# A change to a kernel

A Trainium2 kernel in raw Bass. Each change is traced through the code before it is run; then its result is given, and at the end why.

## The inputs

From the reference program:

~~~python
D_MODEL = 2048
BATCH = 1
SEQ = 512
DEPTH = 1
DEC_BATCH = 8
DEC_SEQ = 8
PAST_LEN = 512
PAGE_SIZE = 128
H_RET = 8
DK_RET = 128
DV_RET = 256
RET_CHUNK = 128
H_SB = 8
D_SB = 128
SB_BLOCK = 128
SB_BIAS_INIT = -8.0
ROPE_BASE = 10000.0
EPS_RMS = 1e-6
EPS_GN = 1e-5
W_RET_QK = H_RET * DK_RET
W_RET_V = H_RET * DV_RET
W_SB = H_SB * D_SB
SPLITS = (W_RET_QK, W_RET_QK, W_RET_V, W_RET_V, W_SB, W_SB, W_SB, W_SB, D_MODEL, D_MODEL)
IN_COLS = 2 * W_RET_QK + 2 * W_RET_V + 4 * W_SB + 2 * D_MODEL
kernel_name = 'retention_stickbreaking_gated_hybrid_step'
_drawn_inputs = setup_inputs
def setup_inputs(seed: int = 0) -> dict:
    key = jax.random.key(seed)
    ks = jax.random.split(key, 14)
    n_pages = PAST_LEN // PAGE_SIZE
    n_used = DEC_BATCH * n_pages
    n_pool = n_used + n_used // 4
    f32 = jnp.float32
    x_prompt = jax.random.normal(ks[0], (BATCH, SEQ, D_MODEL), f32)
    x_sample = jax.random.normal(ks[1], (DEC_BATCH, DEC_SEQ, D_MODEL), f32)
    state_ret = 0.5 * jax.random.normal(ks[2], (DEPTH, DEC_BATCH, H_RET, DK_RET, DV_RET), f32)
    cache_sb_k = jax.random.normal(ks[3], (DEPTH, n_pool, PAGE_SIZE, H_SB, D_SB), f32)
    cache_sb_v = jax.random.normal(ks[4], (DEPTH, n_pool, PAGE_SIZE, H_SB, D_SB), f32)
    page_table = jax.random.permutation(ks[5], n_pool)[:n_used].reshape(DEC_BATCH, n_pages).astype(jnp.int32)
    norm_gain = 1.0 + 0.01 * jax.random.normal(ks[6], (DEPTH, D_MODEL), f32)
    w_in = jax.random.normal(ks[7], (DEPTH, D_MODEL, IN_COLS), f32) * D_MODEL ** -0.5
    sb_bias = SB_BIAS_INIT + 0.1 * jax.random.normal(ks[13], (DEPTH, H_SB), f32)
    ret_gn_gain = 1.0 + 0.01 * jax.random.normal(ks[8], (DEPTH, W_RET_V), f32)
    w_ret_proj = jax.random.normal(ks[9], (DEPTH, W_RET_V, D_MODEL), f32) * W_RET_V ** -0.5
    w_sb_proj = jax.random.normal(ks[10], (DEPTH, W_SB, D_MODEL), f32) * W_SB ** -0.5
    w_out = jax.random.normal(ks[11], (DEPTH, D_MODEL, D_MODEL), f32) * D_MODEL ** -0.5
    final_norm_gain = 1.0 + 0.01 * jax.random.normal(ks[12], (D_MODEL,), f32)
    return {'x_prompt': x_prompt, 'x_sample': x_sample, 'state_ret': state_ret,
            'cache_sb_k': cache_sb_k, 'cache_sb_v': cache_sb_v, 'page_table': page_table,
            'norm_gain': norm_gain, 'w_in': w_in, 'sb_bias': sb_bias, 'ret_gn_gain': ret_gn_gain,
            'w_ret_proj': w_ret_proj, 'w_sb_proj': w_sb_proj, 'w_out': w_out,
            'final_norm_gain': final_norm_gain}
def setup_inputs(seed=0):
    import zlib
    import numpy as np
    out = dict(_drawn_inputs(seed))
    spreads = {}
    factors = {'cache_sb_k': 8.0,
     'cache_sb_v': 8.0,
     'norm_gain': 3.785,
     'sb_bias': 8.0,
     'ret_gn_gain': 8.0,
     'w_sb_proj': 8.0,
     'final_norm_gain': 5.807}
    for name, (base, spread) in spreads.items():
        noise = np.random.default_rng([zlib.crc32(name.encode()), seed]).standard_normal(out[name].shape)
        drawn = base * np.exp(spread * noise) if base else spread * noise
        out[name] = __import__('jax').numpy.asarray(drawn.astype(out[name].dtype))
    for name, factor in factors.items():
        out[name] = (out[name] * factor).astype(out[name].dtype)
    return out
~~~

## The kernel

This version passes the check below. Parts that the changes do not touch are left out, as marked.

~~~python
from contextlib import ExitStack
import numpy as np
import concourse.bass as bass
from concourse import mybir
F32 = mybir.dt.float32
F32R = mybir.dt.float32r
I32 = mybir.dt.int32
ALU = mybir.AluOpType
ACT = mybir.ActivationFunctionType
P = 128
D_MODEL = 2048
SEQ = 512
NB, TS = 8, 8
NS = NB * TS
T = SEQ + NS
HALF = T // 2
H = 8
D = 128
DV = 256
PAGES = 4
KT = D_MODEL // P
# ... lines 22 to 24 left out
SCALE = float(D) ** -0.5
EPS_RMS, EPS_GN = 1e-6, 1e-5
BIG = 1e38
NO = -1e30
# ... lines 29 to 35 stand in the diff
def per(loads, act0=0, act1=0, dve0=0, dve1=0, **more):
    out = {k: v * (loads // 2) for k, v in _W.items()}
    return out | {"acc_act0": act0, "acc_act1": act1, "acc_dve0": dve0, "acc_dve1": dve1,
                  "acc_read0": act0 + dve0, "acc_read1": act1 + dve1} | more
PER_SB = {k: 2 * v for k, v in _PAIR.items()} | dict(
    z_act0=6, z_act1=1, z_act2=1, z_act3=5, z_dve1=5, z_dve2=5, z_dve3=4, z_read0=6, z_read1=6, z_read2=6, z_read3=9,
    qs=1, zq_ready=2, o_ev=1, lh_done=3, ll_done=3, w_ln=4, l_raw=4, l_ready=4, x_raw=4, x_ready=4, a_ready=4,
    kn=2, vn=2, k_out=32, v_out=32, br=1, b_out=16, gate_raw=1, ln_made=1, sig_made=1,
# ... lines 44 to 52 stand in the diff
        self.eng, self.sems, self.n, self.loop = eng, sems, {}, None
    def value(self, name):
        n = self.n.get(name, 0)
        if self.loop is None:
            return n
        i, first, each, _ = self.loop
        return i * each.get(name, 0) + (n - first * each.get(name, 0))
    def take(self, name, k=1):
        self.n[name] = self.n.get(name, 0) + k
        self.eng.wait_ge(self.sems[name], self.value(name))
# ... lines 63 to 69 left out
    def past(self, name, k):
        v = self.value(name) + k
        if not (isinstance(v, int) and v <= 0):
            self.eng.wait_ge(self.sems[name], v)
    def settle(self):
        self.eng.sem_inc(self.sems["settled"], 1)
    def skip(self, name, k=1):
        self.n[name] = self.n.get(name, 0) + k
    def enter(self, i, first, each):
        self.loop = (i, first, each, dict(self.n))
    def leave(self, turns):
        _, _, each, before = self.loop
        for name, n in self.n.items():
            one = n - before.get(name, 0)
# ... lines 84 to 86 left out
def build(nc, x_prompt, x_sample, state_ret, cache_k, cache_v, page_table, norm_gain, w_in, sb_bias, gn_gain,
# ... lines 88 to 90 left out
    with ctx:
# ... lines 92 to 95 left out
        S = {n: ctx.enter_context(nc.semaphore(n)) for n in names}
        top = [1152]
        def sb(name, shape, dt=F32, at=None):
            size = int(np.prod(shape[1:])) * 4
            if at is None:
                at = top[0]
                top[0] = at + (size + 31) // 32 * 32
            return nc.alloc_sbuf_tensor_at(name, list(shape), dt, offset=at), at + (size + 31) // 32 * 32
        x_at = top[0]
        XH, _ = sb("XH", [P, KT, T], F32R)
        XL, _ = sb("XL", [P, KT, T], F32R)
        t_at = top[0]
        TH, tl_at = sb("TH", [P, 3, 8, HALF], F32R)
        TL, _ = sb("TL", [P, 3, 8, HALF], F32R)
        raw_at = top[0]
        RAW, _ = sb("RAW", [P, 5, 8, P])
        HI, _ = sb("HI", [P, 3, 8, P], F32R)
        LO, _ = sb("LO", [P, 3, 8, P], F32R)
        IDENT, _ = sb("IDENT", [P, P])
        SBB, _ = sb("SBB", [P, H])
        BIAS, _ = sb("BIAS", [P, 1])
        PT, _ = sb("PT", [1, NB * PAGES], I32)
        SSQ, _ = sb("SSQ", [P, 8])
        RSTD, _ = sb("RSTD", [P, 8])
        ws = top[0]
        XN, _ = sb("XN", [P, 5, D_MODEL], at=t_at)
        JUNK, _ = sb("JUNK", [P, D_MODEL], at=raw_at + 2 * 4096)
        QK_, at = sb("QK_", [P, 2, T], at=ws)
        VG, at = sb("VG", [P, 2, T], at=at)
        KN, _ = sb("KN", [P, 5, P], at=at)
        GS_T, _ = sb("GS_T", [P, 2, T], at=at)
        LH, at = sb("LH", [P, ZS0], F32R, at=at)
        NGB, _ = sb("NGB", [P, D_MODEL], at=at)
        RLR, _ = sb("RLR", [P, 8, T], at=at)
        RLB, _ = sb("RLB", [P, 8, T], F32R, at=at)
        KV, at = sb("KV", [P, NB, 4 * P], at=at)
        UO, _ = sb("UO", [P, 2, P], at=at)
        OV, _ = sb("OV", [P, 2, P], at=at)
        ZQ, at = sb("ZQ", [P, 4 * P], at=at)
        RHB, _ = sb("RHB", [P, 8, T], F32R, at=at)
        T1R, _ = sb("T1R", [P, 8, HALF], at=at)
        NGR, _ = sb("NGR", [1, D_MODEL], at=at)
        ZZ, at = sb("ZZ", [P, ZW + 24], at=at)
        LO_, _ = sb("LO_", [P, ZS0], F32R, at=at)
        LL, at = sb("LL", [P, ZW], at=at)
        VN, at = sb("VN", [P, 5, P], at=at)
        QS, at = sb("QS", [P, NS + 24], at=at)
        MATSR, at = sb("MATSR", [P, 2, P], F32R, at=at)
        GG, at = sb("GG", [P, T], at=at)
# ... lines 145 to 147 left out
        TLR, _ = sb("TLR", [P, 3, 8, HALF], at=tl_at)
        RQK, at = sb("RQK", [P, 2, T], at=ws)
        RT, at = sb("RT", [P, 2, T], at=at)
        RG, at = sb("RG", [P, 2, T], at=at)
        r_at = at
        RCS, at = sb("RCS", [P, 2, T], at=at)
# ... lines 154 to 179 stand in the diff
        MQH, at = sb("MQH", [P, 3, 8, HALF], F32R, at=t_at)
        MQL, at = sb("MQL", [P, 3, 8, HALF], F32R, at=at)
        assert at <= raw_at, at
        MGI, at = sb("MGI", [P, 2, 3, T], at=ws)
        assert at <= r_at, at
        TRAW, at = sb("TRAW", [P, 4, 8, HALF], at=r_at)
        assert at <= 229344, at
        TTH, at = sb("TTH", [P, 4, 8, HALF], F32R, at=x_at)
        TTL, at = sb("TTL", [P, 4, 8, HALF], F32R, at=at)
        assert at <= t_at, at
        YA, at = sb("YA", [P, 2, T], at=ws)
        YB, at = sb("YB", [P, 2, T], at=at)
        HH, at = sb("HH", [P, 5, D_MODEL], at=at)
        assert at <= 229344, at
        GT, _ = sb("GT", [P, 2, T], at=t_at + 50688)
        F2, at = sb("F2", [P, 2, 2 * P], at=r_at + KT * T * 4)
        SQ, at = sb("SQ", [P, 5, 8], at=at)
        assert at <= 229344, at
        ACC = [ctx.enter_context(nc.psum_tensor(f"ACC{s}", [P, 2, 512], F32)) for s in range(2)]
        Z = [ctx.enter_context(nc.psum_tensor(f"Z{s}", [P, 512], F32)) for s in range(4)]
        def acc(s):
            return ACC[s][:, :, 0:HALF]
        def one(ap):
            return ap.rearrange("p (o n) -> p o n", o=1)
        def two(ap):
            return ap.rearrange("p (a b) -> p a b", a=2)
        BANK = [ACC[0][:, 0, 0:HALF], ACC[0][:, 1, 0:HALF], ACC[1][:, 0, 0:HALF], ACC[1][:, 1, 0:HALF]]
        PAIRS = 2 * (H - 1) + 8 + 3 * H + 8
        SRC, SLOT, INTO = (2, 4, 3, 2, 1, 0, 4), (2, 0, 1, 2, 0, 1, 0), (0, 1, 2, 3, 0, 2, 3)
# ... lines 209 to 218 left out
        def _(sp):
            t = Tally(sp, S)
            rot = [0]
# ... lines 222 to 237 left out
            sp.dma_start(SBB[:], sb_bias[0:1, :].broadcast_to([P, H])).then_inc(S["vecs"], 16)
# ... lines 239 to 242 left out
            def keys(h, b):
# ... lines 244 to 298 left out
            def branch_out(h):
                t.take("br")
                t.settle()
                sp.dma_start(d_b[bass.ds(h - 1, 1)].rearrange("o p n -> p (o n)"), GG[:, :]).then_inc(S["b_out"], 16)
# ... lines 303 to 527 left out
        def _(pe):
# ... lines 529 to 555 left out
            def transpose(out, in_):
                return pe.transpose(out, in_, IDENT[0:in_.shape[0], 0:in_.shape[0]])
            def tokens_back(n):
                rows = P if n < 4 else NS
# ... lines 560 to 597 left out
            def product(n, oper=OPER, hook=None):
                xh, xl = oper[n]
                to, w = BANK[INTO[n]], SLOT[n]
# ... lines 601 to 664 left out
            def sb_attention(q):
# ... lines 666 to 682 left out
                if q == 1:
# ... lines 684 to 688 left out
                    mm.then_inc(S["z_dve2"], 1)
                    t.room("z_read3")
                    t.settle()
                    transpose(Z[3][0:NS, P:2 * P], VG[:, 0, SEQ:T]).then_inc(S["z_dve3"], 1)
# ... lines 693 to 695 left out
                if q == 4:
# ... lines 697 to 700 left out
                    suffix(0, 0, [1, 2, 3]).then_inc(S["z_dve2"], 1)
                    group_back()
                if q == 5:
                    t.room("z_read2")
                    suffix(1, 0, [2, 3]).then_inc(S["z_dve2"], 1)
                if q == 6:
                    t.room("z_read2")
                    suffix(2, 0, [3])
                    suffix(3, 256, []).then_inc(S["z_dve2"], 1)
# ... lines 710 to 713 left out
                if q == 9:
# ... lines 715 to 719 left out
                    mm.then_inc(S["z_dve2"], 1)
                if q == 9:
# ... lines 722 to 731 left out
                    pe.matmul(Z[3][0:NS, 256:256 + NS], UPPER[0:NS, 0:NS], ln, start=True, stop=True)\
                        .then_inc(S["z_dve3"], 1)
                if q == 11:
# ... lines 735 to 746 left out
                    mm.then_inc(S["z_dve3"], 1)
                if q == 12:
# ... lines 749 to 752 left out
                    mm.then_inc(S["z_dve3"], 1)
            def new_keys():
# ... lines 755 to 757 left out
                mm.then_inc(S["z_act0"], 1)
                t.room("z_read1")
                t.settle()
                transpose(Z[1][0:NS, 0:P], QK_[:, 1, SEQ:T]).then_inc(S["z_dve1"], 1)
# ... lines 762 to 797 left out
            with pe.Fori(1, 4) as i:
                t.enter(i, 1, PER_PSB)
                for p in range(4):
                    unit(RHB, RLB, 0, "act", units=1)
# ... lines 802 to 808 stand in the diff
                for c in (2 * g, 2 * g + 1):
                    o = Z[g][:, (c % 2) * DV:(c % 2 + 1) * DV]
                    mm = pe.matmul(o, PR[:, c, :], RVN[:, c, :], start=True, stop=c == 0)
# ... lines 812 to 836 stand in the diff
                    t.take("on", 4)
                t.room(f"z_read{g}")
                for c in range(4):
                    mm = transpose(Z[g][:, c * P:(c + 1) * P], ON[:, c, g * P:(g + 1) * P])
                mm.then_inc(S[f"z_dve{g}"], 1)
# ... lines 842 to 857 stand in the diff
                for g, z in ((0, 2), (1, 1)):
                    t.room(f"z_read{z}")
# ... lines 860 to 870 stand in the diff
                for c in range(4):
                    mm = pe.matmul(Z[0][:, c * P:(c + 1) * P], RQK[:, 1, c * P:(c + 1) * P],
                                   RQK[:, 0, c * P:(c + 1) * P], start=True, stop=True)
                mm.then_inc(S["z_dve0"], 1)
                t.room("z_read1")
                for c in range(4):
                    mm = transpose(Z[1][:, c * P:(c + 1) * P], RQK[:, 1, c * P:(c + 1) * P])
# ... lines 878 to 888 stand in the diff
                        mm = pe.matmul(Z[z][:, (c % 2) * DV:(c % 2 + 1) * DV], KD[:, c, :], RVN[:, c, :],
                                       start=True, stop=True)
                    mm.then_inc(S[f"z_dve{z}"], 1)
# ... lines 892 to 897 stand in the diff
                    chunk_states()
            def head(attend):
                for u in range(3):
# ... lines 901 to 932 left out
            def back(k, src):
# ... lines 934 to 940 left out
                transpose(Z[2 + k][0:NS, 0:P], src[:, k, SEQ:T]).then_inc(S[f"z_dve{2 + k}"], 1)
# ... lines 942 to 971 left out
            for pos, n in enumerate(LAST):
                xh, xl = OPER_M[n]
                to, w = BANK[0 if pos == 6 else INTO[n]], SLOT[pos]
# ... lines 975 to 1000 left out
        def _(act):
            t = Tally(act, S)
            splits = [0]
            def split():
# ... lines 1005 to 1010 left out
                act.activation(HI[:, s // 2, s % 2 * QK:(s % 2 + 1) * QK, :], RAW[:, r, (n % 2) * QK:(n % 2 + 1) * QK, :],
                               ACT.Copy).then_inc(S[f"hi_full{s}"], 1)
            act.preload_act_table_set("natural_log_exp_and_others")
            for n in range(6):
                if n < 5:
                    rows = P if n < 4 else NS
# ... lines 1017 to 1027 left out
                if n >= 1:
                    m = n - 1
                    rows = P if m < 4 else NS
# ... lines 1031 to 1111 left out
            def sb_attention(n, a):
# ... lines 1113 to 1134 left out
                if n == 5:
# ... lines 1136 to 1142 left out
                    act.activation(GG[:, :], GG[:, :], ACT.Ln, bias=1.0).then_inc(S["ln_made"], 1)
# ... lines 1144 to 1149 left out
                if n == 8:
# ... lines 1151 to 1153 left out
                    act.activation(GG[:, :], GG[:, :], ACT.Exp).then_inc(S["sig_made"], 1)
# ... lines 1155 to 1163 left out
            def new_keys():
# ... lines 1165 to 1167 left out
                act.drain().then_inc(S["z_read0"], 1)
            def x_high(to, raw, k):
                act.wait_ge(S["t_raw"], k)
                act.activation(to, raw, ACT.Copy).then_inc(S["rh_done"], 1)
# ... lines 1172 to 1214 left out
            def branch_high(k):
                act.activation(RHB[:, k:k + 2, :], RLR[:, k:k + 2, :], ACT.Copy).then_inc(S["rh_done"], 1)
# ... lines 1217 to 1233 left out
            for k in range(16):
# ... lines 1235 to 1246 left out
                act.activation(two(MO[:, s, :]), acc(s), ACT.Copy).then_inc(S["m_ready"], 1)
                act.drain().then_inc(S[f"acc_read{s}"], 1)
            def rstd(lo, hi_):
# ... lines 1250 to 1255 left out
                for c in range(lo, hi_):
                    act.activation(NM5[:, c:c + 1], NM5[:, c:c + 1], ACT.Copy, scale=RS5[:, c:c + 1])
                act.drain()
            def apply_norm(lo, hi_, g):
                rstd(lo, hi_)
                for c in range(lo, hi_):
# ... lines 1262 to 1286 stand in the diff
                if n == 8:
                    t.past("comb", 0)
                    t.settle()
# ... lines 1290 to 1312 stand in the diff
                        if a is None and u in (0, 2):
                            t.take(f"g_out{u // 2}", 16)
                        if a is not None and u == 0:
                            t.take("qd")
                        if a is not None and u == 1:
                            t.take("s_out", 16)
# ... lines 1319 to 1366 left out
            def r_high(k):
                act.activation(XH[:, k:k + 2, :], RRAW[:, k:k + 2, :], ACT.Copy).then_inc(S["rh_done"], 1)
# ... lines 1369 to 1396 left out
            def late_high(c0):
                t.take("t_ready")
                act.activation(MQH[:, 1:3, bass.ds(c0, 1), :].rearrange("p a k n -> p a (k n)"), two(MGI[:, 1, 0, :]),
                               ACT.Copy).then_inc(S["rh_done"], 1)
            def t_high(j, lo_, hi_, raws):
                act.wait_ge(S["t_made"], raws)
                act.activation(TTH[:, j, lo_:hi_, :], TRAW[:, j, lo_:hi_, :], ACT.Copy).then_inc(S["rh_done"], 1)
# ... lines 1404 to 1421 left out
            def squares(k, lo_, hi_, spare):
                for n in range(lo_, hi_):
                    rows = P if n < 4 else NS
# ... lines 1425 to 1435 left out
            def scaled(n):
                act.activation(HH[:, n, :], HH[:, n, :], ACT.Copy, scale=RSTD[:, n:n + 1]).then_inc(S["y_act"], 1)
# ... lines 1438 to 1465 left out
        def _(dve):
# ... lines 1467 to 1478 left out
            def scale_rows(n):
                rows = P if n < 4 else NS
# ... lines 1481 to 1489 left out
            for n in range(5):
                rows = P if n < 4 else NS
# ... lines 1492 to 1511 left out
                dve.tensor_tensor(dst[:, 1, 0:HALF], dst[:, 1, 0:HALF], BANK[2], ALU.add).then_inc(S["comb"], 1)
                t.past("prod", 0)
                dve.tensor_tensor(dst[:, 0, HALF:T], dst[:, 0, HALF:T], BANK[3], ALU.add).then_inc(S["comb"], 1)
# ... lines 1515 to 1547 left out
                dve.tensor_tensor(dst[:, 0, HALF:T], dst[:, 0, 0:HALF], BANK[1], ALU.add).then_inc(S["comb"], 1)
# ... lines 1549 to 1552 left out
                dve.tensor_tensor(dst[:, 1, 0:HALF], dst[:, 0, HALF:T], BANK[2], ALU.add).then_inc(S["comb"], 1)
# ... lines 1554 to 1557 left out
                dve.tensor_tensor(dst[:, 1, HALF:T], dst[:, 1, 0:HALF], BANK[3], ALU.add).then_inc(S["comb"], 1)
                dve.tensor_tensor(dst[:, 0, HALF:T], dst[:, 0, HALF:T], BANK[3], ALU.add).then_inc(S["comb"], 1)
# ... lines 1560 to 1562 left out
                dve.tensor_tensor(dst[:, 0, 0:HALF], dst[:, 0, 0:HALF], BANK[0], ALU.add).then_inc(S["comb"], 1)
# ... lines 1564 to 1585 left out
                dve.tensor_copy(KV[:, b, :], Z[1][:, :]).then_inc(S["z_read1"], 1)
# ... lines 1587 to 1610 left out
            def sb_attention(n):
# ... lines 1612 to 1648 left out
                if n == 13:
                    t.take("z_dve3")
                    by_sample = "p (b t) -> p b t"
                    dve.tensor_tensor(GG[:, SEQ:T].rearrange(by_sample, b=NB),
                                      Z[3][:, 0:256].rearrange("p (b s) -> p b s", b=NB)[:, :, 0:TS],
                                      GG[:, SEQ:T].rearrange(by_sample, b=NB), ALU.mult).then_inc(S["br"], 1)
                    dve.drain().then_inc(S["z_read3"], 1)
# ... lines 1656 to 1727 left out
            def silu_parts(n):
                if n == 4:
                    argument(RT, RT, RG)
                if n == 6:
# ... lines 1732 to 1735 left out
                    dve.drain().then_inc(S["gain_used"], 1)
            def prompt_states():
# ... lines 1738 to 1742 left out
                dve.drain().then_inc(S["z_read1"], 1)
# ... lines 1744 to 1747 left out
                dve.scalar_tensor_tensor(SP_[:, 3, :], SP_[:, 2, :], TAB[:, T_GC:T_GC + 1], Z[2][:, DV:2 * DV],
                                         ALU.mult, ALU.add).then_inc(S["s_ready"], 1)
                dve.drain().then_inc(S["z_read2"], 1)
            def normalise(lo_, hi_, zb):
                for c in range(lo_, hi_):
                    dve.bn_stats(STAT[:, c, :], zb[:, (c - lo_) * DV:(c - lo_ + 1) * DV])
                dve.drain()
                for c in range(lo_, hi_):
                    ins = dve.bn_aggr(MV[:, c, :], STAT[:, c, :])
                ins.then_inc(S["stat"], 1)
            def sample_state(j):
                s = j % 2
                t.take("z_dve2")
                dve.scalar_tensor_tensor(ST[:, s, :, :], ST[:, s, :, :], TAB[:, T_G8:T_G8 + 1],
                                         Z[2][:, :].rearrange("p (k e) -> p k e", k=2), ALU.mult, ALU.add)\
                    .then_inc(S["st_new"], 1)
                dve.drain().then_inc(S["z_read2"], 1)
                if j == 3:
                    dve.drain().then_inc(S["tab_used"], 1)
            def gated(g):
                t.take(f"z_dve{g}")
                dve.tensor_tensor(RT[:, g, 0:SEQ], Z[g][:, :], RG[:, g, 0:SEQ], ALU.mult)
                dve.drain().then_inc(S[f"z_read{g}"], 1)
            def gated_samples():
                t.take("z_dve3")
# ... lines 1773 to 1782 stand in the diff
                if n == 0:
                    prompt_states()
                if n == 3:
                    t.take("z_dve0")
                    normalise(0, 2, Z[0])
# ... lines 1788 to 1793 left out
                if n in (8, 9):
                    gated(n - 8)
                if n == 11:
# ... lines 1797 to 1803 stand in the diff
                    gated_samples()
                if n == 20:
                    t.take("r_out", 16)
# ... lines 1807 to 1812 stand in the diff
                    dve.drain()
                if part == 2:
                    dve.tensor_tensor(RQK[:, :, :], RQK[:, :, :], RTT[:, :, :], ALU.add).then_inc(S["rot"], 1)
# ... lines 1816 to 1825 stand in the diff
                    dve.tensor_tensor(PR[:, :, :], Z[0][:, :].rearrange("p (c n) -> p c n", c=4),
                                      one(TAB[:, T_DP:T_DP + P]).broadcast_to([P, 4, P]), ALU.mult)\
# ... lines 1828 to 1846 stand in the diff
                        if a is None and u == 0:
                            gate_parts(n, RG, RTT)
                        if a is not None:
# ... lines 1850 to 1852 left out
                    pair(dst, (RG, RQK, RVT)[u], after)
            GR_TO = (RQK, RCS, RQK, RG, RQK, RG, RQK, RG)
            for k in range(3, 8):
                def after(n):
                    if k > 3:
# ... lines 1858 to 1863 stand in the diff
                head(i - 1)
                t.leave(H - 1)
            for u in range(8):
                def after(n):
                    if u:
                        gate_parts(n, GR_TO[u - 1], RTT if u < 3 else RT)
# ... lines 1870 to 1901 left out
            def operand(j, i):
                if j == 2:
                    ins = dve.tensor_tensor(raw(2, i), quarter_of(0, 1), quarter_of(0, 0), ALU.subtract)
                if j == 0:
                    ins = dve.tensor_tensor(raw(0, i), quarter_of(1, 1), raw(2, i), ALU.subtract)
                if j == 1:
                    ins = dve.tensor_tensor(raw(1, i), quarter_of(1, 1), quarter_of(0, 1), ALU.subtract)
                if j == 3:
                    ins = dve.tensor_tensor(raw(3, i), quarter_of(1, 0), raw(0, i), ALU.subtract)
                ins.then_inc(S["t_made"], 1)
                dve.drain()
            def early_low(i):
                t.take("rh_done")
                dve.tensor_tensor(MQL[:, 0, bass.ds(i, 1), :], quarter_of(0, 0), MQH[:, 0, bass.ds(i, 1), :].bitcast(F32),
                                  ALU.subtract).then_inc(S["merged"], 1)
            def late_low(i):
                t.take("rh_done")
                dve.tensor_tensor(MQL[:, 1:3, bass.ds(i, 1), :].rearrange("p a k n -> p a (k n)"), two(MGI[:, 1, 0, :]),
                                  MQH[:, 1:3, bass.ds(i, 1), :].rearrange("p a k n -> p a (k n)").bitcast(F32),
                                  ALU.subtract).then_inc(S["merged"], 1)
# ... lines 1922 to 1945 left out
            def t_low(j, lo_, hi_):
                t.take("rh_done")
                dve.tensor_tensor(TTL[:, j, lo_:hi_, :], TRAW[:, j, lo_:hi_, :], TTH[:, j, lo_:hi_, :].bitcast(F32),
                                  ALU.subtract).then_inc(S["lows_made"], 1)
# ... lines 1950 to 1971 left out
            def add(c, s):
# ... lines 1973 to 1979 left out
                dve.tensor_tensor(cols, cols, Z[2 + s][0:NS, 0:P], ALU.add).then_inc(S["h_sum"], 1)
                dve.drain().then_inc(S[f"z_read{2 + s}"], 1)
            def weigh(k, lo_, hi_):
# ... lines 1983 to 1987 left out
                ins = dve.tensor_tensor(cols, cols, one(F2[:, k % 2, :]).broadcast_to([P, m - lo_, 2 * P]), ALU.mult)
                if hi_ == 5:
                    cols = HH[0:NS, 4, 2 * k * P:2 * (k + 1) * P]
                    ins = dve.tensor_tensor(cols, cols, F2[0:NS, k % 2, :], ALU.mult)
                ins.then_inc(S["weighed"], 1)
# ... lines 1993 to 2016 left out
            def last_sum(to, a, b, done):
                t.past("prod", done)
                dve.tensor_tensor(to, a, b, ALU.add).then_inc(S["comb"], 1)
# ... lines 2020 to 2027 left out
            dve.tensor_tensor(RAW[:, 4], RAW[:, 1], RAW[:, 4], ALU.subtract).then_inc(S["sum_made"], 1)
# ... lines 2029 to 2048 left out
            def scaled(n):
                rows = P if n < 4 else NS
# ... lines 2051 to 2066 left out
        def _(pool):
# ... lines 2068 to 2080 left out
            def mask(buf, fill, raw, ready, g):
                t.take(raw)
                t.settle()
                for o in ((0,), (512,), (896, 1152))[g]:
                    ins = causal(buf, o, fill)
                ins.then_inc(S[ready], 1)
            def sb_attention():
# ... lines 2088 to 2099 left out
                t.settle()
                causal_new(ZZ, NO).then_inc(S["x_ready"], 1)
            with pool.Fori(0, H) as i:
                t.enter(i, 0, PER_SB)
                sb_attention()
                t.leave(H)
# ... lines 2106 to 2112 stand in the diff
                t.take("rot")
                if not first:
                    t.take("st_new", 4)
                    t.settle()
# ... lines 2117 to 2125 stand in the diff
                t.enter(i, 1, PER_RET)
                new_head(False)
                t.leave(H - 1)
_INS = ["x_prompt", "x_sample", "state_ret", "cache_sb_k", "cache_sb_v", "page_table", "norm_gain", "w_in",
        "sb_bias", "ret_gn_gain", "w_ret_proj", "w_sb_proj", "w_out", "final_norm_gain"]
_OUTS = [(1, SEQ, D_MODEL), (NB, TS, D_MODEL), (1, 1, H, D, DV), (1, 1, SEQ, H, D), (1, 1, SEQ, H, D),
         (1, NB, H, D, DV), (1, NB, TS, H, D), (1, NB, TS, H, D)]
def constants():
# ... lines 2134 to 2142 left out
    rope[0] = np.concatenate([np.cos(ang), np.cos(ang)])
    rope[1] = np.concatenate([-np.sin(ang), np.sin(ang)])
    tab = np.zeros((H, P, T_W), np.float64)
    i = np.arange(P)
    for h in range(H):
# ... lines 2148 to 2161 stand in the diff
        tab[h, :, T_QS:T_QS + TS] = np.exp(lg * (np.arange(TS) + 1))[None, :]
    return {"const_mats": mats, "const_rope": rope, "const_tab": tab.astype(np.float32)}
def kernel(**inputs):
# ... lines 2165 to 2177 left out
~~~

## The check

Each version is built for the chip and then run in the instruction-level simulator with its race detector on. The run must end, and the outputs must be finite and agree with the reference within bounds. A version can fail by a data race, a semaphore race, a deadlock, NaN or inf, wrong values, a read of memory that it has not written, or a refusal by the build. The simulator fills memory that was never written with NaN and refuses most reads of bytes that still belong to an earlier tile.

## Change 1, to the kernel above

~~~diff
--- before.py
+++ after.py
@@ -29,7 +29,8 @@
 SEG = [(0, 512), (512, 384), (896, 384)]
 BLK = [(0, 512), (512, 384), (896, 256), (1152, 128)]
 ZS0, ZN0, ZW = 1280, 1536, 1600
-T_DP, T_DS, T_KP, T_KS, T_GC, T_G8, T_QP, T_QS, T_KC, T_W = 0, 128, 192, 193, 201, 202, 203, 331, 339, 340
+T_DP, T_DS, T_KP, T_KM, T_KR, T_KC, T_MV, T_SV, T_SK, T_GC, T_G8, T_QP, T_QS, T_W = \
+    0, 128, 160, 161, 162, 163, 164, 165, 166, 167, 168, 169, 297, 305
 _W = {f"{n}{s}": k for n, k, r in (("raw_in", 16, 2), ("raw_free", 1, 2), ("hi_full", 1, 4), ("w_full", 1, 4),
                                    ("w_free", 1, 4)) for s in range(r)}
 _PAIR = dict(a11_in=16, a21_in=16, a22_in=16, a12_in=16, sum_made=4, hi_made=7, lo_made=7, prod=7, comb=7, p1_copied=1)
@@ -44,9 +45,9 @@
     **{f"k_in{b}": 64 for b in range(8)}, **{f"v_in{b}": 64 for b in range(8)})
 PER_PSB = per(4, act0=2, act1=2, m_ready=4, m_out0=32, m_out1=32)
 PER_RET = {k: 3 * v for k, v in _PAIR.items()} | dict(
-    z_dve0=4, z_dve1=3, z_act1=2, z_dve2=5, z_act2=1, z_dve3=3, z_read0=4, z_read1=5, z_read2=6, z_read3=3, stat=3,
-    on=5, kd=1, qd=1, p_ready=2, km=4, s_ready=1, st_in0=64, st_in1=64, st_new=4, st_out0=64, st_out1=64, r_ready=1, r_out=16,
-    rvn=3, rot=1, tab_in=16, tab_used=1, gain_in=16, gain_used=1, s_out=16, gate_raw=1, ln_made=1, sig_made=1, ks_made=1, swapped=1)
+    z_act0=1, z_dve0=3, z_dve1=3, z_act1=2, z_dve2=5, z_act2=1, z_dve3=3, z_read0=4, z_read1=5, z_read2=6, z_read3=3, stat=3,
+    on=6, kd=1, qd=1, p_ready=1, km=1, s_ready=1, st_in0=64, st_in1=64, st_new=4, st_out0=64, st_out1=64, r_ready=1, r_out=16,
+    rvn=2, rot=1, tab_in=16, tab_used=1, gain_in=16, gain_used=1, s_out=16, gate_raw=1, ln_made=1, sig_made=1, ks_made=1, swapped=2)
 PER_C = per(4, dve0=1, dve1=1, mg_in0=48, mg_in1=48, mg_used=2, t_ready=2, rh_done=2, merged=2, t_made=4)
 class Tally:
     def __init__(self, eng, sems):
@@ -154,26 +155,33 @@
         RTT, _ = sb("RTT", [P, 2, T], at=at)
         PR, at = sb("PR", [P, 4, P], at=at)
         QD, at = sb("QD", [P, 3, P], at=at)
-        PS, at = sb("PS", [NS, 2, NS], at=at)
-        at += 512
+        PSF, at = sb("PSF", [P, 2, 32], at=at)
+        PSA, at = sb("PSA", [P, 2, 32], at=at)
+        PSH, at = sb("PSH", [P, 2, 32], F32R, at=at)
+        at += 256
         RVT, _ = sb("RVT", [P, 2, T], at=at)
         SP_, at = sb("SP_", [P, 4, DV], at=at)
         at += 512
-        RVN, at = sb("RVN", [P, 5, DV], at=at)
+        RVN, at = sb("RVN", [P, 4, DV], at=at)
         TAB, at = sb("TAB", [P, T_W], at=at)
         GN2, at = sb("GN2", [P, 2], at=at)
-        KD, _ = sb("KD", [P, 4, P], at=at + 1024)
-        KS, _ = sb("KS", [NS, P], at=at)
-        KSB, _ = sb("KSB", [P, 2, P], F32R, at=at + 4096)
-        ON, at = sb("ON", [P, 5, DV], at=at)
-        KMB, at = sb("KMB", [P, 2, 2, 2, P], F32R, at=at)
-        RVS, at = sb("RVS", [P, DV], F32R, at=at)
+        KD, _ = sb("KD", [P, 4, P], at=at)
+        VREP, _ = sb("VREP", [P, 2, 2, 4, 4, TS], at=at)
+        VHI, _ = sb("VHI", [P, 2, DV], F32R, at=at + 2048)
+        VALL, _ = sb("VALL", [P, 2, DV], at=at + 4096)
+        ON, at = sb("ON", [P, 6, DV], at=at)
+        KHI, at = sb("KHI", [P, 2, P], F32R, at=at)
+        KALL, at = sb("KALL", [P, 2, P], at=at)
+        KREP, _ = sb("KREP", [P, 2, 4, 4, TS], at=at)
+        KOP, at = sb("KOP", [P, 2, P], F32R, at=at)
+        VOP, at = sb("VOP", [P, 2, DV], F32R, at=at)
+        POP, at = sb("POP", [P, 2, 4, 32], F32R, at=at)
         ST, at = sb("ST", [P, 2, 2, DV], at=at)
-        QM, at = sb("QM", [P, NB, NS], at=at)
-        STAT, at = sb("STAT", [P, 5, 6], at=at)
-        MV, at = sb("MV", [P, 5, 2], at=at)
-        RS5, at = sb("RS5", [P, 5], at=at)
-        NM5, at = sb("NM5", [P, 5], at=at)
+        QM, at = sb("QM", [P, NS + 24], at=at)
+        STAT, at = sb("STAT", [P, 6, 6], at=at)
+        MV, at = sb("MV", [P, 6, 2], at=at)
+        RS5, at = sb("RS5", [P, 6], at=at)
+        NM5, at = sb("NM5", [P, 6], at=at)
         assert at <= 229344, at
         RRAW, at = sb("RRAW", [P, KT, T], at=r_at)
         assert at <= 229344, at
@@ -802,7 +810,7 @@
                 t.leave(3)
             def chunk_outputs(g):
                 if g == 0:
-                    t.take("p_ready", 2)
+                    t.take("p_ready")
                     t.take("qd")
                     t.take("s_ready")
                 t.room(f"z_read{g}")
@@ -812,25 +820,26 @@
                     if c:
                         mm = pe.matmul(o, QD[:, c - 1, :], SP_[:, c - 1, :], start=False, stop=True)
                 mm.then_inc(S[f"z_dve{g}"], 1)
-            def sample_pair(j):
-                s = j % 2
-                if j == 0:
+            def sample_rows(g):
+                t.take("st_in0", 32)
+                t.take("st_in1", 32)
+                if g == 0:
+                    t.take("km")
                     t.room("z_read3")
-                    t.settle()
-                    pe.matmul(Z[3][:, 0:DV], PS[:, :, :].rearrange("p k n -> p (k n)"), RVN[0:NS, 4, :],
-                              start=True, stop=False)
-                t.take(f"st_in{s}", 32)
-                for k in range(2):
-                    mm = pe.matmul(Z[3][k * NS:(k + 1) * NS, 0:DV], QM[:, 2 * j + k, :], ST[:, s, k, :],
-                                   start=False, stop=j == 3)
-                if j == 3:
+                out = Z[3][:, g * DV:(g + 1) * DV]
+                pe.matmul(out, POP[:, g, :, :].rearrange("p b n -> p (b n)"), VOP[:, g, :], start=True, stop=False)
+                for j in range(4):
+                    b = 4 * g + j
+                    mm = pe.matmul(out[32 * j:32 * j + 32, :], QM[:, b * TS:b * TS + 32], ST[:, j // 2, j % 2, :],
+                                   start=False, stop=True)
+                if g == 1:
                     mm.then_inc(S["z_dve3"], 1)
-                t.take("km")
+            def sample_states(j):
                 t.room("z_read2")
                 for k in range(2):
-                    z = Z[2][:, k * DV:(k + 1) * DV]
-                    pe.matmul(z, KMB[:, 0, s, k, :], RVS[:, :], start=True, stop=False)
-                    mm = pe.matmul(z, KMB[:, 1, s, k, :], RVS[:, :], start=False, stop=True)
+                    g, r = j // 2, 32 * (2 * j + k - j // 2 * 4)
+                    mm = pe.matmul(Z[2][:, k * DV:(k + 1) * DV], KOP[r:r + 32, g, :], VOP[r:r + 32, g, :],
+                                   start=True, stop=True)
                 mm.then_inc(S["z_dve2"], 1)
             def normed_back(g):
                 if g == 0:
@@ -842,16 +851,18 @@
             def ret_attention(n):
                 if n in (1, 2):
                     chunk_outputs(n - 1)
-                if n in (2, 4, 9, 11):
-                    sample_pair({2: 0, 4: 1, 9: 2, 11: 3}[n])
+                if n in (2, 10):
+                    sample_rows(n // 10)
+                if n in (2, 4, 10, 11):
+                    sample_states({2: 0, 4: 1, 10: 2, 11: 3}[n])
                 if n in (6, 7):
                     normed_back(n - 6)
                 if n == 15:
-                    t.take("on")
+                    t.take("on", 2)
                     t.room("z_read3")
                     t.settle()
-                    for g in range(2):
-                        mm = transpose(Z[3][:, g * P:(g + 1) * P], ON[:, 4, g * P:(g + 1) * P])
+                    for q in range(4):
+                        mm = transpose(Z[3][:, q * P:(q + 1) * P], ON[:, 4 + q // 2, q % 2 * P:(q % 2 + 1) * P])
                     mm.then_inc(S["z_dve3"], 1)
             def values_by_token():
                 t.past("comb", 0)
@@ -860,11 +871,14 @@
                     for c in range(4):
                         mm = transpose(Z[z][:, c * P:(c + 1) * P], RVT[:, g, c * P:(c + 1) * P])
                     mm.then_inc(S[f"z_act{z}"], 1)
+            def sample_values():
+                t.skip("swapped")
+                t.take("swapped")
                 t.room("z_read0")
-                t.settle()
-                for g in range(2):
-                    mm = transpose(Z[0][0:NS, g * P:(g + 1) * P], RVT[:, g, SEQ:T])
-                mm.then_inc(S["z_dve0"], 1)
+                for q in range(4):
+                    mm = transpose(Z[0][:, q * P:(q + 1) * P],
+                                   VREP[:, q % 2, q // 2, :, :, :].rearrange("p b c n -> p (b c n)"))
+                mm.then_inc(S["z_act0"], 1)
             def query_key():
                 t.take("rot")
                 t.room("z_read0")
@@ -878,11 +892,16 @@
                 mm.then_inc(S["z_act1"], 1)
                 t.room("z_read3")
                 t.settle()
-                pe.matmul(Z[3][0:NS, 0:NS], RQK[:, 1, SEQ:T], RQK[:, 0, SEQ:T], start=True, stop=True)
-                transpose(Z[3][0:NS, P:2 * P], RQK[:, 1, SEQ:T]).then_inc(S["z_dve3"], 1)
+                keys = [KREP[:, g, :, :, :].rearrange("p b c n -> p (b c n)") for g in range(2)]
+                for g in range(2):
+                    o = SEQ + g * 32
+                    pe.matmul(Z[3][:, g * 32:(g + 1) * 32], keys[g], RQK[:, 0, o:o + 32], start=True, stop=True)
+                for g in range(2):
+                    mm = transpose(Z[3][:, (1 + g) * P:(2 + g) * P], keys[g])
+                mm.then_inc(S["z_dve3"], 1)
             def chunk_states():
                 t.take("kd")
-                t.take("rvn", 3)
+                t.take("rvn", 2)
                 for z, cc in ((1, (0, 1)), (2, (2, 3))):
                     t.room(f"z_read{z}")
                     for c in cc:
@@ -892,6 +911,8 @@
             def ret_new(n):
                 if n == 15:
                     values_by_token()
+                if n == 16:
+                    sample_values()
                 if n == 17:
                     query_key()
                 if n == 19:
@@ -1262,25 +1283,13 @@
                     act.activation(ON[:, c, :], Z[g][:, (c - lo) * DV:(c - lo + 1) * DV], ACT.Identity,
                                    scale=RS5[:, c:c + 1], bias=NM5[:, c:c + 1]).then_inc(S["on"], 1)
                 act.drain().then_inc(S[f"z_read{g}"], 1)
-            def keys_by_sample(j):
-                for k in range(2):
-                    m = T_KS + 2 * j + k
-                    ins = act.activation(KMB[:, :, j % 2, k, :], KSB[:, :, :].bitcast(F32), ACT.Copy,
-                                         scale=TAB[:, m:m + 1])
-                ins.then_inc(S["km"], 1)
             def ret_attention(n, a):
                 if n == 4:
                     apply_norm(0, 2, 0)
                 if n == 5:
                     apply_norm(2, 4, 1)
-                if n in (6, 8):
-                    t.take("st_new")
-                    t.settle()
-                    keys_by_sample(n // 2 - 1)
-                if n == 8:
-                    t.skip("st_new", 2)
                 if n == 13:
-                    apply_norm(4, 5, 3)
+                    apply_norm(4, 6, 3)
                 if n == 18:
                     act.dma_start(d_r[bass.ds(2 * a, 2)].rearrange("c p n -> p c n"), RT[:, :, :]).then_inc(S["r_out"], 16)
             def ret_new(n):
@@ -1290,23 +1299,34 @@
                     for a, b in ((0, 64), (64, 0)):
                         ins = act.activation(RTT[b:b + 64, :, :], RQK[a:a + 64, :, :], ACT.Copy)
                     ins.then_inc(S["swapped"], 1)
+                if n == 15:
+                    t.past("comb", 0)
+                    t.take("rot")
+                    for g in range(2):
+                        rows = RVT[:, g, SEQ:T].rearrange("p (m b c n) -> p m b c n", m=2, b=4, c=1)
+                        for m in range(2):
+                            act.activation(VREP[:, g, m, :, :, :], rows[:, m].broadcast_to([P, 4, 4, TS]), ACT.Copy)
+                    rows = RQK[:, 1, SEQ:T].rearrange("p (m b c n) -> p m b c n", m=2, b=4, c=1)
+                    for m in range(2):
+                        ins = act.activation(KREP[:, m, :, :, :], rows[:, m].broadcast_to([P, 4, 4, TS]), ACT.Copy)
+                    ins.then_inc(S["swapped"], 1)
                 if n == 17:
                     for g, z in ((0, 2), (1, 1)):
                         t.take(f"z_act{z}")
                         act.activation(RVN[:, 0:4, g * P:(g + 1) * P], Z[z][:, :].rearrange("p (n d) -> p n d", n=4),
                                        ACT.Copy).then_inc(S["rvn"], 1)
                         act.drain().then_inc(S[f"z_read{z}"], 1)
+                    t.take("tab_in", 16)
+                    t.take("z_act0")
+                    rows = Z[0][:, :].rearrange("p (g d) -> p g d", g=2)
+                    act.activation(VHI[:, :, :], rows, ACT.Copy)
+                    act.activation(VALL[:, :, :], rows, ACT.Copy, scale=TAB[:, T_MV:T_MV + 1]).then_inc(S["ks_made"], 1)
+                    act.drain().then_inc(S["z_read0"], 1)
                 if n == 19:
-                    t.take("tab_in", 16)
                     t.take("z_act1")
                     act.activation(KD[:, :, :], Z[1][:, :].rearrange("p (n d) -> p n d", n=4), ACT.Copy,
                                    scale=TAB[:, T_KP:T_KP + 1]).then_inc(S["kd"], 1)
                     act.drain().then_inc(S["z_read1"], 1)
-                if n == 20:
-                    t.take("ks_made")
-                    t.settle()
-                    keys_by_sample(0)
-                    keys_by_sample(1)
             def head(a):
                 for u, dst in enumerate((RQK, RVT, RG)):
                     def ready():
@@ -1773,10 +1793,10 @@
                 for g in range(2):
                     by_token = Z[3][:, g * P:(g + 1) * P]
                     by_token = bass.AP(by_token.tensor, by_token.offset,
-                                       [list(by_token.ap[0]), [2 * TS, NB // 2], [NS + TS, 2], [1, TS]])
-                    pairs = "p (m k t) -> p m k t"
-                    ins = dve.tensor_tensor(RT[:, g, SEQ:T].rearrange(pairs, k=2, t=TS), by_token,
-                                            RG[:, g, SEQ:T].rearrange(pairs, k=2, t=TS), ALU.mult)
+                                       [list(by_token.ap[0]), [2 * P, 2], [32, 4], [1, TS]])
+                    groups = "p (m k t) -> p m k t"
+                    ins = dve.tensor_tensor(RT[:, g, SEQ:T].rearrange(groups, k=4, t=TS), by_token,
+                                            RG[:, g, SEQ:T].rearrange(groups, k=4, t=TS), ALU.mult)
                 ins.then_inc(S["r_ready"], 1)
                 dve.drain().then_inc(S["z_read3"], 1)
             def ret_attention(n):
@@ -1797,7 +1817,7 @@
                     sample_state(2)
                 if n == 12:
                     t.take("z_dve3")
-                    normalise(4, 5, Z[3])
+                    normalise(4, 6, Z[3])
                 if n == 13:
                     sample_state(3)
                 if n == 16:
@@ -1807,6 +1827,7 @@
             def rotary(part):
                 if part == 0:
                     t.take("swapped")
+                    t.skip("swapped")
                     dve.tensor_tensor(RTT[:, :, :], RTT[:, :, :], one(RCS[:, 1, :]).broadcast_to([P, 2, T]), ALU.mult)
                 if part == 1:
                     dve.tensor_tensor(RQK[:, :, :], RQK[:, :, :], one(RCS[:, 0, :]).broadcast_to([P, 2, T]), ALU.mult)
@@ -1816,10 +1837,6 @@
             def ret_new(n):
                 if n in (10, 11, 12):
                     rotary(n - 10)
-                if n == 17:
-                    t.take("z_dve0")
-                    dve.tensor_copy(RVN[0:NS, 4, :], Z[0][0:NS, 0:DV]).then_inc(S["rvn"], 1)
-                    dve.drain().then_inc(S["z_read0"], 1)
                 if n == 19:
                     t.take("tab_in", 16)
                     t.take("z_dve0")
@@ -1828,19 +1845,25 @@
                         .then_inc(S["p_ready"], 1)
                     dve.drain().then_inc(S["z_read0"], 1)
                     t.take("z_dve3")
-                    dve.tensor_tensor(PS[:, :, :], one(Z[3][0:NS, 0:NS]).broadcast_to([NS, 2, NS]),
-                                      one(TAB[0:NS, T_DS:T_DS + NS]).broadcast_to([NS, 2, NS]), ALU.mult)\
-                        .then_inc(S["p_ready"], 1)
-                    dve.tensor_scalar(KS[:, :], Z[3][0:NS, P:2 * P], TAB[0:NS, T_KC:T_KC + 1], None, ALU.mult)
+                    dve.tensor_tensor(PSF[:, :, :], Z[3][:, 0:64].rearrange("p (g n) -> p g n", g=2),
+                                      one(TAB[:, T_DS:T_DS + 32]).broadcast_to([P, 2, 32]), ALU.mult)
+                    rows = Z[3][:, P:3 * P].rearrange("p (g d) -> p g d", g=2)
+                    dve.tensor_scalar(KHI[:, :, :], rows, TAB[:, T_KC:T_KC + 1], None, ALU.mult)
+                    dve.tensor_scalar(KALL[:, :, :], rows, TAB[:, T_KR:T_KR + 1], None, ALU.mult)
                     dve.drain().then_inc(S["z_read3"], 1)
-                    dve.tensor_copy(KSB[0:NS, 0, :], KS[:, :])
-                    dve.tensor_copy(KSB[NS:P, 0, :], KS[:, :])
-                    dve.tensor_copy(RVS[0:NS, :], RVN[0:NS, 4, :])
+                    dve.tensor_copy(PSH[:, :, :], PSF[:, :, :])
+                    dve.tensor_scalar(PSA[:, :, :], PSF[:, :, :], TAB[:, T_KM:T_KM + 1], None, ALU.mult)
                     dve.drain()
-                    dve.tensor_tensor(KSB[0:NS, 1, :], KS[:, :], KSB[0:NS, 0, :].bitcast(F32), ALU.subtract)
-                    dve.tensor_tensor(KSB[NS:P, 1, :], KS[:, :], KSB[0:NS, 0, :].bitcast(F32), ALU.subtract)
-                    dve.tensor_tensor(RVS[NS:P, :], RVN[0:NS, 4, :], RVS[0:NS, :].bitcast(F32), ALU.subtract)
-                    dve.drain().then_inc(S["ks_made"], 1)
+                    for g in range(2):
+                        dve.scalar_tensor_tensor(POP[:, g, :, 0:TS], PSH[:, g, :].rearrange("p (b n) -> p b n", b=4).bitcast(F32),
+                                                 TAB[:, T_SK:T_SK + 1], PSA[:, g, :].rearrange("p (b n) -> p b n", b=4),
+                                                 ALU.mult, ALU.add)
+                    dve.scalar_tensor_tensor(KOP[:, :, :], KHI[:, :, :].bitcast(F32), TAB[:, T_SK:T_SK + 1], KALL[:, :, :],
+                                             ALU.mult, ALU.add)
+                    t.take("ks_made")
+                    dve.scalar_tensor_tensor(VOP[:, :, :], VHI[:, :, :].bitcast(F32), TAB[:, T_SV:T_SV + 1], VALL[:, :, :],
+                                             ALU.mult, ALU.add)
+                    dve.drain().then_inc(S["km"], 1)
             def head(a):
                 for u, dst in enumerate((RQK, RVT, RG)):
                     def after(n):
@@ -1858,6 +1881,9 @@
                         gate_parts(n, (RG, RQK)[k % 2], RTT)
                 pair((RQK, RG)[k % 2], (RG, RQK)[k % 2] if k > 3 else None, after)
             dve.wait_ge(S["rope_in"], 16)
+            none = XH[:, 0, 0:2 * P].bitcast(F32).rearrange("p (g b n) -> p g b n", g=2, b=4)
+            dve.tensor_tensor(POP[:, :, :, :], none, none, ALU.subtract)
+            dve.drain()
             head(None)
             with dve.Fori(1, H) as i:
                 t.enter(i, 1, PER_RET)
@@ -2106,7 +2132,7 @@
             pool.wait_ge(S["prod"], 7 * (2 * (H - 1) + 3) + 1)
             for s in range(2):
                 pool.wait_ge(S[f"m_out{s}"], 16 * 8)
-            pool.memset(QM[:, :, :], 0.0)
+            pool.memset(QM[:, :], 0.0)
             pool.drain()
             def new_head(first):
                 t.take("tab_in", 16)
@@ -2117,9 +2143,8 @@
                 qp = TAB[:, T_QP:T_QP + P].rearrange("p (o n) -> p o n", o=1).broadcast_to([P, 3, P])
                 pool.tensor_tensor(QD[:, :, :], RQK[:, 0, P:SEQ].rearrange("p (c n) -> p c n", c=3), qp, ALU.mult)
                 qs = TAB[:, T_QS:T_QS + TS].rearrange("p (o n) -> p o n", o=1).broadcast_to([P, NB, TS])
-                diag = QM[:, :, :].rearrange("p b n -> p (b n)")
-                diag = bass.AP(diag.tensor, diag.offset, [list(diag.ap[0]), [NS + TS, NB], [1, TS]])
-                pool.tensor_tensor(diag, RQK[:, 0, SEQ:T].rearrange("p (b n) -> p b n", b=NB), qs, ALU.mult)\
+                pool.tensor_tensor(QM[:, 0:NS].rearrange("p (b n) -> p b n", b=NB),
+                                   RQK[:, 0, SEQ:T].rearrange("p (b n) -> p b n", b=NB), qs, ALU.mult)\
                     .then_inc(S["qd"], 1)
             new_head(True)
             with pool.Fori(1, H) as i:
@@ -2148,14 +2173,18 @@
         lg = np.log1p(-np.exp2(-5.0 - h))
         diff = i[None, :] - i[:, None]
         tab[h, :, T_DP:T_DP + P] = np.where(diff >= 0, np.exp(lg * np.maximum(diff, 0)), 0) * SCALE
-        s = np.arange(NS)
-        ds_ = s[None, :] - s[:, None]
-        same = s[None, :] // TS == s[:, None] // TS
-        tab[h, 0:NS, T_DS:T_DS + NS] = np.where(same & (ds_ >= 0), np.exp(lg * np.maximum(ds_, 0)), 0) * SCALE
+        own, rep, tok = i // 32, i % 32 // TS, i % TS
+        to, at = np.arange(32) // TS, np.arange(32) % TS
+        later = at[None, :] - tok[:, None]
+        tab[h, :, T_DS:T_DS + 32] = np.where((own[:, None] == to[None, :]) & (later >= 0),
+                                             np.exp(lg * np.maximum(later, 0)), 0) * SCALE
+        tab[h, :, T_KM] = rep // 2
+        tab[h, :, T_KC] = np.exp(lg * (TS - 1 - tok)) * SCALE
+        tab[h, :, T_KR] = tab[h, :, T_KC] * (rep // 2)
+        tab[h, :, T_SK] = 1 - 2 * (rep // 2)
+        tab[h, :, T_MV] = rep % 2
+        tab[h, :, T_SV] = 1 - 2 * (rep % 2)
         tab[h, :, T_KP] = np.exp(lg * (P - 1 - i)) * SCALE
-        own = s // TS
-        tab[h, :, T_KS:T_KS + NB] = np.concatenate([own, own])[:, None] == np.arange(NB)[None, :]
-        tab[h, 0:NS, T_KC] = np.exp(lg * (TS - 1 - s % TS)) * SCALE
         tab[h, :, T_GC] = np.exp(lg * P)
         tab[h, :, T_G8] = np.exp(lg * TS)
         tab[h, :, T_QP:T_QP + P] = np.exp(lg * (i + 1))[None, :]
~~~

### Trace

1. The diff, hunk by hunk.
- Table columns are renumbered; T_W goes from 340 to 305.
- `PER_RET` gets z_act0=1, z_dve0=3, on=6, p_ready=1, km=1, rvn=2, swapped=2.
- Layout: PS, KS, KSB, KMB and RVS go. PSF, PSA, PSH, VREP, VHI, VALL, KHI, KALL, KREP, KOP, VOP and POP come. RVN has 4 chunks, ON 6, QM 88 columns.
- PE: `sample_pair` becomes `sample_rows(g)` on Z[3] and `sample_states(j)` on Z[2]. There are four ON transposes, `sample_values` on Z[0], and replicated keys in `query_key`.
- ACT: `keys_by_sample` goes; replication is added at n=15, VHI/VALL at n=17.
- DVE: new read of Z[3] by token, `normalise(4, 6)`, split operands at n=19, POP zeroed before `head(None)`.
- Pool: QM is memset and written densely.
- Host table: masks by own, rep and tok.

2. Space. Byte changes are RVN -1024, TAB -128, ON +1024, the split operands +6144 against KMB+RVS -5120, QM -1696, STAT +32. The sum is -768, so the tail shrinks. RTT's overlay stays level: PR 2048, QD 1536, three buffers of 256, then 256, total 4608.

3. Overlays, with A after GN2: KD and VREP are A..A+2048, VHI to A+4096, VALL to A+6144, and ON covers all 6144. Does ACT's KD write at n=19 hit VREP while PE reads it? ACT takes `z_act1`, issued in `query_key` at n=17, after the n=16 transposes. The Trainium skill (TensorE page) says matmuls complete in program order, so this closes. VALL covers ON[:, 4:6], which PE reads at n=15; ACT waits for `z_act0` from n=16. VREP covers ON[:, 0:2], read at n=6; DVE takes `z_dve0` at n=8 and later `comb` increments reach ACT. Closed.

4. KREP and KOP share 1024 bytes. KOP is written after DVE's `z_dve3` take, which follows every PE read of KREP. Closed.

5. Semaphores. `swapped`: ACT increments at n=8 and n=15. DVE waits for 1 and skips 1; PE skips 1 and waits for 2. In loop trip i=1 these are 3 and 4, at i=7 15 and 16. The second increment follows ACT's take of `rot`, which follows DVE's wait. `z_read0`: fills are chunk output, normed_back, sample_values and query_key, four reads against 4. `z_dve0` falls to 3 and `z_act0` rises to 1. `on`: 2+2+2=6; PE takes 4+2. `rvn`: 2 and 2. `st_in0`: PE takes 32 twice, 64. `z_dve3` stays 3. All agree.

6. Deadlock? ACT at n=17 waits for PE's n=16 transposes, which need ACT's n=15. PE's n=17 fill then needs ACT's n=17 read. The order is a chain. PE at n=10 now needs both ST slots. Slot 1 reloads after pair 1 goes out, whose `st_new` precedes n=10. The sync-engine lines are left out; no printed line closes a cycle.

7. POP's first contents. Relative to ws, RHB is 32768..51200 and POP is 44288..45312. Does DVE zero POP while PE reads RHB? DVE waits for `rope_in`, and RCS at 13824..18432 overlaps RLB (14336..32768), so that load itself must follow the projection. The gating line is left out. The printed lines give no fault. `none` minus itself is 0 for finite XH.

8. Values. Partition p is 32*own+8*rep+tok. VREP[:, q%2, q//2] gives Z[0] columns (m, d), matching `(g d)`. POP is PSH for rep 0,1 and PSF-PSH for 2,3; VOP is high for even rep and low for odd. The four products hh, hl, lh, ll sum per sample. KALL uses KC*(rep//2) and KHI uses KC, the same factor for rep 2 and 3. POP columns 8:32 stay zero. QM for b=7 reads 56..88, inside 88, with 64..88 zero from the memset. The token view strides 256, 32 and 1 match samples 4m+k. Values hold.

9. DVE hazards at n=19: PSF is drained before PSH/PSA, and those before POP. KHI and KALL are covered by the drains. VOP waits for `ks_made`, attached to the second of two in-order ACT instructions. QM rewrites wait for `st_new` 4, past `sample_rows(1)`. Closed.

10. `sample_rows` in PSUM: the POP matmul (K=128, M=128) starts columns g*256..; four K=128, M=32 matmuls then add at partitions 0, 32, 64, 96. These are different column tiles on disjoint partitions, which the Trainium skill (PSUM page) allows in one bank. The start at g=1 clears bits after g=0 is complete, so nothing is lost.

11. `sample_states`: `mm = pe.matmul(Z[2][:, k * DV:(k + 1) * DV], KOP[r:r + 32, g, :], VOP[r:r + 32, g, :],`. For j=0, r=0 then 32; j=1 gives 64 then 96; j=2 gives 0 then 32; j=3 gives 64 then 96. Each contracts 32 partitions, so the pair sits in row groups 0/1 or 2/3. Both write all 128 partitions, k=0 at bytes 0..1023 and k=1 at 1024..2047 of the same bank Z[2]. Does anything separate them? `t.room("z_read2")` stands before the loop, and the only increment is after the second. Matmuls on distinct row groups run concurrently. The Trainium skill (PSUM page) states that different row tiles may not access one bank at the same time, disjoint columns included, and that software must order them. The replaced lines used all 128 rows of KMB and RVS, one row tile. This suspicion does not close.

12. Weighing. Storage, counts and arithmetic close on the printed lines, apart from the unseen load gates of steps 6 and 7. What stays open is the pair of 32-row matmuls into Z[2], first met at n=2 of the loop's first trip and again for every j. It is present on every trip, though whether the checker models concurrent row tiles is uncertain. The forecast is a PSUM bank conflict there; if that is not modelled, the version should pass.

Verdict before the run: it fails with a data race (chance of passing: 50 in 100).

### Result

The version failed with a data race.

~~~text
PsumBankConflict: PSUM bank conflict (core 0): PE WRITE(Z2) and the earlier PE WRITE(Z2) both use PSUM bank 6, partitions 0-31, and nothing orders them: the earlier instruction is PE instruction #6629 and engine PE is only synchronized with PE instructions through #6544. PSUM collision: two Tensor Engine matmuls from different row tiles (stationary operands at SBUF partitions 0 and 32, tiling mode 32x128) write the same PSUM bank quadrant (partitions 0-127 and 0-127) without ordering. The PE array runs different row tiles of one tiling mode concurrently; on trn2 this is NRT error 1004 (PSUM_COLLISION) at 4 or more fp32 columns per matmul and silently wrong sums at 1-2 columns.
Prior Instruction I-6915 :  PE Matmult wait:S[z_read2]>=R[PE_tmp_6912] out=[dt.float32@Z2_set:[[512, 128], [1, 256]]] in=[dt.float32r@VOP_111_set:[[512, 32], [1, 256]], dt.float32r@KOP_110_set:[[256, 32], [1, 128]]] start_tensor_calc=True stop_tensor_calc=True tile_size=(32, 128) tile_position=(0, 0) 
Current Instruction I-6916 :  PE Matmult out=[dt.float32@Z2_set+256:[[512, 128], [1, 256]]] in=[dt.float32r@VOP_111_set+16384:[[512, 32], [1, 256]], dt.float32r@KOP_110_set+8192:[[256, 32], [1, 128]]] start_tensor_calc=True stop_tensor_calc=True tile_size=(32, 128) tile_position=(32, 0)  update:S[z_dve2]++1
~~~

## Trying a fix

Step 11 found this: I-6915 and I-6916 are the k=0 and k=1 matmuls of `sample_states`, row tiles 0 and 32, sharing bank 6 (Z2). A repair must make PE wait for k=0's completion before k=1; PE alone takes `km` in the printed lines, so it can carry that.

~~~diff
--- before.py
+++ after.py
@@ -47,5 +47,5 @@
 PER_RET = {k: 3 * v for k, v in _PAIR.items()} | dict(
     z_act0=1, z_dve0=3, z_dve1=3, z_act1=2, z_dve2=5, z_act2=1, z_dve3=3, z_read0=4, z_read1=5, z_read2=6, z_read3=3, stat=3,
-    on=6, kd=1, qd=1, p_ready=1, km=1, s_ready=1, st_in0=64, st_in1=64, st_new=4, st_out0=64, st_out1=64, r_ready=1, r_out=16,
+    on=6, kd=1, qd=1, p_ready=1, km=5, s_ready=1, st_in0=64, st_in1=64, st_new=4, st_out0=64, st_out1=64, r_ready=1, r_out=16,
     rvn=2, rot=1, tab_in=16, tab_used=1, gain_in=16, gain_used=1, s_out=16, gate_raw=1, ln_made=1, sig_made=1, ks_made=1, swapped=2)
 PER_C = per(4, dve0=1, dve1=1, mg_in0=48, mg_in1=48, mg_used=2, t_ready=2, rh_done=2, merged=2, t_made=4)
@@ -841,4 +841,8 @@
                     mm = pe.matmul(Z[2][:, k * DV:(k + 1) * DV], KOP[r:r + 32, g, :], VOP[r:r + 32, g, :],
                                    start=True, stop=True)
+                    if k == 0:
+                        mm.then_inc(S["km"], 1)
+                        t.take("km")
+                        t.settle()
                 mm.then_inc(S["z_dve2"], 1)
             def normed_back(g):
~~~

Each k=1 matmul now follows a wait on k=0's own completion, so the two row tiles no longer overlap. `km` rises five times per head, one DVE and four PE, matching five PE takes. DVE's next increment follows PE's n=17 `z_dve3`, after all four waits, so no semaphore race is expected. The risks are a left-out user of `km`, or a later fault that the stop at n=2 hid, such as the unseen load gates. Chance of passing: 73 in 100.

The patched version passed the check.

The run confirms that the wait on `km` removes the conflict and that the new count of 5 per head holds; the patched version was not run on a chip. The patch cures the fault: k=1 starts only after k=0 has completed. It gives up the overlap of the two row tiles and keeps the change otherwise. The wait was one possible repair and not the only one, as the try's "must" suggests: two row tiles may also write different banks. No run left `t.settle()` out of the patch, so its need is not proven. The printed lines show no other place to mend.

## Why change 1 failed

The deciding rule is on the Trainium skill's PSUM page: different row tiles may not write one bank at once, and software must order them; queue order on PE is not enough. Before the change each pair was a single row tile over the full contraction, which kept it safe. A run on a chip would be exposed to it: the page measured error 1004 for such writes at 4 or more columns, and these have 256. This kernel was not run on one.

The trace in hindsight. Step 11 decided it: it found the right pair, rows, bank and missing wait. Recounted, the space change is -768 bytes, POP lies at 44288..45312 from ws, and the row starts are 0/32, 64/96, 0/32, 64/96. The result settles the doubt in step 12 whether the checker models row tiles. Steps 6 and 7 rested on left-out load gates; the message names neither as a fault, and the patched version passed with the double take of `st_in0` and `st_in1` and the zeroing of POP untouched. For `ON[:, 0:2]` step 3 names only the read at n=6, while `normed_back` reads it at n=7 too, which `gated` at n=9 follows.

To carry over. When a change cuts a matmul's contraction into slices of fewer than 128 rows, list each slice's start partition beside the PSUM bank and quadrants it writes, and look for a wait on the earlier matmul's completion or an explicit drain between any two different row tiles of one tiling mode that share a bank and a quadrant.
